# A change to a kernel

A Trainium2 kernel in Tile. Each change is traced through the code before it is run; then its result is given, and at the end why.

## The inputs

From the reference program:

~~~python
D_MODEL = 2048
BATCH = 1
SEQ = 256
DEPTH = 2
DEC_BATCH = 8
DEC_SEQ = 8
PAST_LEN = 1024
PAGE_SIZE = 128
N_META = 16
N_MIXERS = 2
N_HGRN_LAYERS = (DEPTH + 1) // 2
N_SWA_LAYERS = DEPTH // 2
HGRN_EXPAND = 128
HGRN_WIDTH = D_MODEL
HGRN_HEADS = HGRN_WIDTH // HGRN_EXPAND
HGRN_DK = HGRN_EXPAND
HGRN_DV = HGRN_WIDTH // HGRN_HEADS
HGRN_CHUNK = 64
SWA_HEAD_DIM = 64
SWA_Q_HEADS = D_MODEL // SWA_HEAD_DIM
SWA_KV_HEADS = SWA_Q_HEADS // 8
SWA_GROUP = SWA_Q_HEADS // SWA_KV_HEADS
SWA_WIDTH = SWA_Q_HEADS * SWA_HEAD_DIM
SWA_KV_WIDTH = SWA_KV_HEADS * SWA_HEAD_DIM
SWA_SCALE = SWA_HEAD_DIM ** -0.5
WINDOW = 128
SWA_BLOCK = 128
DEEPNORM_ALPHA = (2.0 * DEPTH) ** 0.25
DEEPNORM_BETA = (8.0 * DEPTH) ** -0.25
LN_EPS = 1e-5
RMS_EPS = 1e-6
kernel_name = 'hybrid_hgrn2_swa_sink_deepnorm_step'
_drawn_inputs = setup_inputs
def setup_inputs(seed: int = 0) -> dict:
    key = jax.random.key(seed)
    ks = jax.random.split(key, 16)
    nrm = jax.random.normal
    f32 = jnp.float32
    swa_in_width = 2 * SWA_WIDTH + 2 * SWA_KV_WIDTH
    return {
        'x_prompt': nrm(ks[0], (BATCH, SEQ, D_MODEL), f32),
        'x_sample': nrm(ks[1], (DEC_BATCH, DEC_SEQ, D_MODEL), f32),
        'state_hgrn': 0.5 * nrm(ks[2], (N_HGRN_LAYERS, DEC_BATCH, HGRN_HEADS, HGRN_DK, HGRN_DV), f32),
        'cache_swa_k': nrm(ks[3], (N_SWA_LAYERS, DEC_BATCH, WINDOW, SWA_KV_HEADS, SWA_HEAD_DIM), f32),
        'cache_swa_v': nrm(ks[4], (N_SWA_LAYERS, DEC_BATCH, WINDOW, SWA_KV_HEADS, SWA_HEAD_DIM), f32),
        'meta_tokens': nrm(ks[5], (N_META, D_MODEL), f32),
        'hgrn_w_in': nrm(ks[6], (N_HGRN_LAYERS, D_MODEL, 4 * HGRN_WIDTH), f32) * D_MODEL ** -0.5,
        'hgrn_lb_logits': 0.1 * nrm(ks[7], (DEPTH + 1, HGRN_WIDTH), f32),
        'hgrn_norm_w': 1.0 + 0.02 * nrm(ks[8], (N_HGRN_LAYERS, HGRN_HEADS, HGRN_DV), f32),
        'hgrn_w_out': nrm(ks[9], (N_HGRN_LAYERS, HGRN_WIDTH, D_MODEL), f32) * (HGRN_WIDTH ** -0.5 * DEEPNORM_BETA),
        'swa_w_in': nrm(ks[10], (N_SWA_LAYERS, D_MODEL, swa_in_width), f32) * D_MODEL ** -0.5,
        'swa_sinks': 0.5 * nrm(ks[11], (N_SWA_LAYERS, SWA_Q_HEADS), f32),
        'swa_w_out': nrm(ks[12], (N_SWA_LAYERS, SWA_WIDTH, D_MODEL), f32) * (SWA_WIDTH ** -0.5 * DEEPNORM_BETA),
        'ln_g': 1.0 + 0.02 * nrm(ks[13], (DEPTH, D_MODEL), f32),
        'ln_b': 0.02 * nrm(ks[14], (DEPTH, D_MODEL), f32),
    }
def setup_inputs(seed=0):
    import zlib
    import numpy as np
    out = dict(_drawn_inputs(seed))
    spreads = {}
    factors = {}
    for name, (base, spread) in spreads.items():
        noise = np.random.default_rng([zlib.crc32(name.encode()), seed]).standard_normal(out[name].shape)
        drawn = base * np.exp(spread * noise) if base else spread * noise
        out[name] = __import__('jax').numpy.asarray(drawn.astype(out[name].dtype))
    for name, factor in factors.items():
        out[name] = (out[name] * factor).astype(out[name].dtype)
    return out
~~~

## The kernel

This version passes the check below. Parts that the changes do not touch are left out, as marked.

~~~python
import math
from contextlib import ExitStack
import numpy as np
import concourse.bass as bass
import concourse.tile as tile
from concourse import mybir
from concourse.masks import make_identity
F32 = mybir.dt.float32
F32R = mybir.dt.float32r
U8 = mybir.dt.uint8
AF = mybir.ActivationFunctionType
ALU = mybir.AluOpType
AX = mybir.AxisListType
PSUM = bass.MemoryType.PSUM
P = 128
D = 2048
KT = D // P
NP = 272
NS = 64
T = NP + NS
TX = T + 2
TM = 16
TY = T - TM
H = 16
ALPHA = (2.0 * 2) ** 0.25
LN_EPS = 1e-5
RMS_EPS = 1e-6
KC = 4
NKC = KT // KC
BIG = 1e30
# ... lines 31 to 85 left out
class Stream:
    def __init__(self, env):
        self.e = env
        self.seq = []
        self.cseq = []
        self.i = 0
        self.nr = 0
        self.nc = 0
        self.nh = 0
        self.tick = 0
        self.side = []
    def add(self, tiles, kouter=False, last_first=True):
        if kouter:
            o = [(t, kc) for kc in range(NKC) for t in tiles]
            self.seq += o
            self.cseq += o
            return
        for t in tiles:
            self.cseq += [(t, kc) for kc in range(NKC)]
            ks = list(range(NKC))
            self.seq += [(t, kc) for kc in (ks[-1:] + ks[:-1] if last_first else ks)]
    def spawn(self, g, w=0):
        self.side.append([self.tick + w, g])
    def raw(self, n, eng=None):
        e = self.e
        while self.nr < min(n, len(self.cseq)):
            t, kc = self.cseq[self.nr]
            rk = t.get("rk", 2)
            if kc % rk == 0:
                r = t.get("pool", e.wraw).tile([P, rk * KC, P], F32, tag="raw", name=f"raw_{t['name']}_{kc}")
# ... lines 116 to 124 left out
    def conv_hi(self, n):
        e = self.e
        while self.nh < min(n, len(self.cseq)):
            t, kc = self.cseq[self.nh]
            self.raw(self.nh + 1)
            hi = t.get("cv", e.cv)(kc).tile([P, KC, P], F32R, tag="whi", name=f"whi_{t['name']}_{kc}")
            e.nc.scalar.copy(hi, t["raw", kc])
            t["hi", kc] = hi
            self.nh += 1
    def conv(self, n):
        e = self.e
        while self.nc < min(n, len(self.cseq)):
            t, kc = self.cseq[self.nc]
            self.conv_hi(self.nc + 1)
            lo = t.get("cv", e.cv)(kc).tile([P, KC, P], F32R, tag="wlo", name=f"wlo_{t['name']}_{kc}")
            hi = t.pop(("hi", kc))
            e.nc.vector.tensor_tensor(lo, t.pop(("raw", kc)), hi.bitcast(F32), op=ALU.subtract)
            t["hl", kc] = (hi, lo)
            self.nc += 1
    def add_rows(self, t):
        self.cseq += [(t, k) for k in range(KT)]
        self.seq += [(t, k) for k in range(KT)]
    def step(self):
        self.tick += 1
        ran = 0
        for ent in list(self.side):
            if ent[0] <= self.tick and ran < 2:
                w = next(ent[1], None)
                ran += w != 0
                if w is None:
                    self.side.remove(ent)
                else:
                    ent[0] = self.tick + max(w, 1)
    def drain(self):
        while self.side:
            self.step()
    def run(self):
        e = self.e
        nc = e.nc
        while self.i < len(self.seq):
# ... lines 165 to 175 left out
            if "ps" not in t:
                bank, tag = t.get("bank", (e.pj, "pj"))
                t["ps"] = bank.tile([P, 512], F32, tag=tag, name=f"pj_{t['name']}")
# ... lines 179 to 201 left out
def hybrid_trunk(tc, x_prompt, x_sample, state_hgrn, cache_k, cache_v, meta, w_in0, lb_logits, norm_w, w_out0,
# ... lines 203 to 209 left out
    with es:
        es.enter_context(tc.manual_schedule())
        pool = lambda name, bufs=1, **kw: es.enter_context(tc.tile_pool(name=name, bufs=bufs, **kw))
        cp = pool("const")
        xps = ExitStack()
        xp = xps.enter_context(tc.tile_pool(name="xhl", bufs=1, side="right"))
        e.wraw = pool("wraw", 4)
        e.wcv = pool("wcv", 10)
        e.cv = lambda kc: e.wcv
        e.pj = pool("pj", 3, space=PSUM)
        lv = pool("lv", 2, space=PSUM)
        mm = pool("mm", 3, space=PSUM)
        def ct(name, shape, dt=F32):
            return cp.tile(shape, dt, tag=name, name=name)
        def pm(name):
            return mm.tile([P, 512], F32, tag="mm", name=name)
        xh = [xp.tile([P, TX], F32R, tag=f"xh{k}", name=f"xh{k}") for k in range(KT)]
        xl = [xp.tile([P, TX], F32R, tag=f"xl{k}", name=f"xl{k}") for k in range(KT)]
        ident = ct("ident", [P, P])
# ... lines 229 to 233 left out
        st = Stream(e)
        def split(hi, lo, src):
            nc.scalar.copy(hi, src)
            nc.vector.tensor_tensor(lo, src, hi.bitcast(F32), op=ALU.subtract)
        oes = ExitStack()
        oh, ol = [], []
        def open_oh():
            op0 = oes.enter_context(tc.tile_pool(name="ohl0", bufs=1, side="right"))
            oh.extend(op0.tile([P, T], F32R, tag=f"oh{k}", name=f"oh{k}") for k in range(KT))
            ol.extend(op0.tile([P, T], F32R, tag=f"ol{k}", name=f"ol{k}") for k in range(KT))
        hes = ExitStack()
        hp1 = hes.enter_context(tc.tile_pool(name="hg1", bufs=1))
        hp = hes.enter_context(tc.tile_pool(name="hg2", bufs=2))
        xes = ExitStack()
        xin = xes.enter_context(tc.tile_pool(name="xin", bufs=1, side="right"))
        wst = xes.enter_context(tc.tile_pool(name="wst", bufs=9, side="right"))
        def tile_of(name, col, w, hi, lo, epi, t0=0, n=T):
            return {"name": name, "col": col, "w": w, "xh": hi, "xl": lo, "epi": epi, "t0": t0, "n": n}
        xc = {}
        def load_x(c0, parts=1):
            t = xin.tile([P, 3, 4 * P], F32, tag=f"xin{c0}", name=f"xin{c0}")
            cs = slice(c0 * P, (c0 + 4) * P)
            w = 4 * P // parts
            for o in range(0, 4 * P, w):
                nc.sync.dma_start(t[:, 0:2, o:o + w],
                                  x_prompt[0, :, c0 * P + o:c0 * P + o + w].rearrange("(j p) d -> p j d", p=P))
                if o == 0:
                    nc.sync.dma_start(t[0:64, 2, :], x_sample.rearrange("b s d -> (b s) d")[:, cs])
                    nc.sync.dma_start(t[64:80, 2, :], meta[:, cs])
            for k in range(4):
                xc[c0 + k] = t[:, :, k * P:(k + 1) * P]
        def busy(n):
            for _ in range(n):
                nc.tensor.matmul(pw[:, 0:128], ones, ones, start=True, stop=True)
        def trans_x(k, ps=None, idle=0):
            t = xc[k]
            ps = pm(f"xT{k}") if ps is None else ps
            nc.tensor.transpose(ps[:, 80:208], t[:, 0, :], ident)
            nc.tensor.transpose(ps[:, 208:336], t[:, 1, :], ident)
            busy(idle)
            nc.tensor.transpose(ps[:, 0:80], t[0:80, 2, :], ident[0:80, 0:80])
            nc.scalar.copy(xh[k][:, 0:NP], ps[:, NS:T])
            nc.scalar.copy(xh[k][:, NP:T], ps[:, 0:NS])
            nc.vector.tensor_tensor(xl[k][:, 0:NP], ps[:, NS:T], xh[k][:, 0:NP].bitcast(F32), op=ALU.subtract)
            nc.vector.tensor_tensor(xl[k][:, NP:T], ps[:, 0:NS], xh[k][:, NP:T].bitcast(F32), op=ALU.subtract)
# ... lines 279 to 281 left out
        mkf = hp1.tile([P, 1024], F32, tag="vm", name="mkf")
# ... lines 283 to 285 left out
        ready = {}
        hd = {}
        one = {}
        for nm, w in (("f", 384), ("qp", 384), ("iT", 384), ("at", 3 * 132), ("a32", 96), ("sq0", 288),
                      ("sq1", 288), ("qi0", 177), ("qi1", 177), ("w64", 72)):
            one[nm] = hp1.tile([P, w], F32, tag=nm, name=nm)
            nc.gpsimd.memset(one[nm], 1.0 if nm == "w64" else 0.0)
        kx, qx = ([], []), ([], [])
        for par in range(2):
            for q in range(1, 4):
                for l, nm, w in ((kx, "kx", 384), (qx, "qx", 384)):
                    l[par].append(hp1.tile([P, w], F32, tag=f"{nm}{q}_{par}", name=f"{nm}{q}_{par}"))
                    nc.gpsimd.memset(l[par][-1], 0.0)
        K2 = hp1.tile([P, P], F32, tag="K2", name="K2")
# ... lines 300 to 346 left out
        def padded(dst, src, func):
            func(dst[:, 0:272], src[:, 0:272])
            func(dst[:, 288:352], src[:, 272:336])
        def head_state(h):
            if h not in hd:
                hd[h] = dict(one, sq=one[f"sq{h % 2}"], qi=one[f"qi{h % 2}"])
            return hd[h]
        def epi_f(h):
            def epi(ps):
                d = head_state(h)
                f = d["f"]
                padded(f, ps, lambda o, i: nc.scalar.activation(o, i, AF.Sigmoid))
                kr = hp.tile([P, 384], F32, tag="kr", name=f"kr{h}")
                d["kr"] = kr
                def chain():
                    yield 2
                    nc.vector.tensor_scalar(f, f, oml[:, h:h + 1], lb[:, h:h + 1], op0=ALU.mult, op1=ALU.add)
                    nc.vector.tensor_scalar(kr, f, -1.0, 1.0, op0=ALU.mult, op1=ALU.add)
                st.spawn(chain())
            return epi
        def epi_q(h):
            def epi(ps):
                d = head_state(h)
                padded(d["qp"], ps, lambda o, i: nc.scalar.copy(o, i))
                st.spawn(head_chain(h))
            return epi
        def epi_i(h):
            def epi(ps):
                d = head_state(h)
                padded(d["iT"], ps, lambda o, i: nc.scalar.copy(o, i))
                ready["i", h] = True
            return epi
        def epi_g(h):
            def epi(ps):
                d = head_state(h)
                sg = hp.tile([P, T], F32, tag="sg", name=f"sg{h}", bufs=3)
                nc.scalar.activation(sg, ps, AF.Sigmoid)
                d["sg"] = sg
                def chain():
                    yield 2
                    nc.vector.tensor_tensor(sg, sg, ps, op=ALU.mult)
                    ready["g", h] = True
                st.spawn(chain())
            return epi
        def halves(t, o, m, n, second=False, b0=0):
            v = t[:, o:o + n].rearrange("p (b two m) -> p b two m", two=2, m=m)
            return v[:, b0:, 1 if second else 0, :]
# ... lines 394 to 406 left out
        def total(h, m, tot, n):
            nb = n // (2 * m)
            o = hp.tile([P, nb], F32, tag=f"tot{2 * m}", name=f"tot{h}_{2 * m}")
            tt = tot[:, 0:2 * nb].rearrange("p (b two) -> p b two", two=2)
            nc.vector.tensor_tensor(o, tt[:, :, 0], tt[:, :, 1], op=ALU.mult)
            return o
        def visit0(h, pa=None):
            if pa is not None:
                for li in range(4):
                    level(hd[h], pa, 96 * li, li)
            if 1 <= h <= H:
                wide_levels(h - 1)
            if h >= 2:
                output(h - 2)
            if 1 <= h <= H:
                d = hd[h - 1]
                d["pk"], d["pv"] = pm(f"pk{h - 1}"), pm(f"pv{h - 1}")
                for j in range(3):
                    nc.tensor.transpose(d["pk"][:, j * P:(j + 1) * P],
                                        (d["kr"] if j < 2 else d["kk"][3])[:, j * P:(j + 1) * P], ident)
                for j in range(3):
                    nc.tensor.transpose(d["pv"][:, j * P:(j + 1) * P], d["iT"][:, j * P:(j + 1) * P], ident)
            if h >= 2:
                st.spawn(normed(h - 2), 1)
        def due(h):
            return all(n < 0 or n >= H or (nm, n) in ready
                       for nm, n in (("i", h - 1), ("b", h - 1), ("at", h - 2), ("S", h - 2)))
        def level(d, pl, o, li, wide=True):
            k, q = d["kk"][min(li, 3)], d["qq"][min(li, 3)]
            for blk in range(3):
                for j in range(4 if blk < 2 else 3 if wide else 1):
                    c = blk * 128 + j * 32
                    nc.tensor.matmul(pl[32 * j:32 * j + 32, o + blk * 32:o + blk * 32 + 32], k[:, c:c + 32],
                                     q[:, c:c + 32], start=True, stop=True, tile_position=(0, 32 * j),
                                     skip_group_check=True)
        def wide_levels(h):
            d = hd[h]
            kk, qq = d["kk"], d["qq"]
            pb = d["pb"] = lv.tile([P, 512], F32, tag="lv", name=f"lv{h}_b")
# ... lines 446 to 481 left out
        def pick(d, pl, o, li, wide=True):
            a32 = d["a32"]
            m0 = li * 96
            r = 96 if wide else 32
            nc.vector.copy_predicated(a32[:, 0:64], mk[:, m0:m0 + 64], pl[:, o:o + 64])
            nc.vector.copy_predicated(a32[0:r, 64:96], mk[0:r, m0 + 64:m0 + 96], pl[0:r, o + 64:o + 96])
# ... lines 488 to 503 left out
        def head_chain(h):
# ... lines 505 to 516 left out
            fs = d["fs"] = hp.tile([P, 8], F32, tag="fs", name=f"fs{h}")
# ... lines 518 to 521 left out
            pa = lv.tile([P, 512], F32, tag="lv", name=f"lv{h}_a")
# ... lines 523 to 532 left out
            tot[16] = hp.tile([P, 17], F32, tag="tot16", name=f"tot{h}_16")
            t8v = t8[:, 0:34].rearrange("p (b two) -> p b two", two=2)
            nc.vector.tensor_tensor(tot[16], t8v[:, :, 0], t8v[:, :, 1], op=ALU.mult)
            s0 = d["s0"] = hp.tile([P, 8, P], F32, tag="s0", name=f"s0_{h}")
# ... lines 537 to 548 left out
            tot[32] = total(h, 16, tot[16], 256)
            nc.vector.tensor_scalar(qq[1][:, 271:272], q8[:, 271:272], t16, None, op0=ALU.mult)
            yield 3
            update(kk[1], qq[1], 32, tot[32], 256, kk[2], qq[2])
            nc.scalar.copy(qi[:, 144:161], qq[1][:, 255:272])
            t64 = total(h, 32, tot[32], 256)
            t128 = d["t128"] = hp.tile([P, 2], F32, tag="t128", name=f"t128_{h}")
            nc.vector.tensor_tensor(t128[:, 0:1], t64[:, 2:3], t64[:, 3:4], op=ALU.mult)
            yield 3
            k64 = kk[2]
# ... lines 559 to 563 left out
            nc.scalar.copy(qi[:, 0:64], qq[2][:, 127:191])
            ready["b", h] = True
            if h < H - 1:
                return
            yield 2
            while not due(H):
                yield 0
            yield 2
            visit0(H)
            yield 1
            attended(h)
            st.spawn(states(h), 1)
            while not due(H + 1):
                yield 0
            yield 3
            visit0(H + 1)
        def states(h):
            d = hd[h]
            pk, pv, fs, s0 = d["pk"], d["pv"], d["fs"], d["s0"]
            quick = h >= H - 2
            V = d["V"] = hp1.tile([P, 3, P], F32, tag="V", name=f"V{h}")
            K = hp1.tile([P, 2, P], F32, tag="K", name=f"K{h}")
            nc.scalar.copy(V.rearrange("p j v -> p (j v)"), pv[:, 0:384])
            nc.scalar.copy(K.rearrange("p j v -> p (j v)"), pk[:, 0:256])
            nc.scalar.copy(K2[0:16, :], pk[0:16, 256:384])
            Ks = hp1.tile([96, 2, P], F32R, tag="Ks", name=f"Ks{h}")
            Vs = hp1.tile([96, 2, P], F32R, tag="Vs", name=f"Vs{h}")
            yield 2 if quick else 4
            while h and ("ns", h - 1) not in ready:
                yield 0
            vm = hp1.tile([P, 8, P], F32R, tag="vm", name=f"vm{h}")
            for u in range(2):
                r = slice(32 + 32 * u, 64 + 32 * u)
                for t, src, again, low in ((Ks, pk, 64, 32), (Vs, pv, 32, 64)):
                    nc.scalar.copy(t[0:32, u, :], src[r, 256:384])
                    nc.scalar.copy(t[again:again + 32, u, :], src[r, 256:384])
                    nc.vector.tensor_tensor(t[low:low + 32, u, :], src[r, 256:384], t[0:32, u, :].bitcast(F32),
                                            op=ALU.subtract)
                nc.gpsimd.tensor_tensor(vm[0:96, 4 * u:4 * u + 4, :],
                                        Vs[:, u, :].bitcast(F32).unsqueeze(1).to_broadcast([96, 4, P]),
                                        cst[0:96, 0:4].unsqueeze(2).to_broadcast([96, 4, P]), op=ALU.mult)
                yield (8 if quick else 9) if u else (3 if quick else 4)
            psp = pm(f"psp{h}")
            for j, (a, v) in enumerate(((K[:, 0, :], V[:, 0, :]), (K[:, 1, :], V[:, 1, :]), (K2, V[:, 2, :]))):
                nc.tensor.matmul(psp[:, j * P:(j + 1) * P], a, v, start=True, stop=True, skip_group_check=True)
            pss = []
            for u in range(2):
                pss.append(pm(f"pss{h}_{u}"))
                nc.tensor.matmul(pss[u], Ks[:, u, :], vm[0:96, 4 * u:4 * u + 4, :].rearrange("p b v -> p (b v)"),
                                 start=True, stop=True)
            yield 1
            S = d["S"] = hp1.tile([P, 2, P], F32, tag="S", name=f"S{h}")
            nc.scalar.copy(S[:, 0, :], psp[:, 0:P])
            nc.vector.scalar_tensor_tensor(S[:, 1, :], S[:, 0, :], d["t128"][:, 0:1], psp[:, P:2 * P], op0=ALU.mult,
                                           op1=ALU.add)
            sp = hp1.tile([P, P], F32, tag="sp", name=f"sp{h}")
            nc.vector.scalar_tensor_tensor(sp, S[:, 1, :], d["t16"], psp[:, 2 * P:3 * P], op0=ALU.mult, op1=ALU.add)
            ready["S", h] = True
            nc.sync.dma_start(st_p[0, 0, h], sp)
            ns = hp1.tile([P, 8, P], F32, tag="vm", name=f"ns{h}")
            nc.gpsimd.tensor_tensor(ns, s0, fs.unsqueeze(2).to_broadcast([P, 8, P]), op=ALU.mult)
            yield 3 if quick else 6
            for u in range(2):
                nu = ns[:, 4 * u:4 * u + 4, :].rearrange("p b v -> p (b v)")
                nc.vector.tensor_tensor(nu, nu, pss[u], op=ALU.add)
            nc.sync.dma_start(st_s[0, :, h].rearrange("b k v -> k b v"), ns)
            ready["ns", h] = True
        def normed(h):
            d = hd[h]
            po = d["po"]
            ss = hp.tile([P, 4], F32, tag="ss", name=f"ss{h}")
            osc = hp1.tile([P, 3, P], F32, tag="osc", name=f"osc{h}")
            for j in range(3):
                nc.scalar.activation(osc[:, j, :], po[:, j * P:(j + 1) * P], AF.Square, accum_out=ss[:, j:j + 1])
            nc.vector.tensor_scalar(ss[:, 0:3], ss[:, 0:3], 1.0 / 128, RMS_EPS, op0=ALU.mult, op1=ALU.add)
            nc.gpsimd.tensor_tensor(ss[:, 0:3], ss[:, 0:3], mhalf[:, 0:3], op=ALU.pow)
            yield 4
            nc.vector.tensor_tensor(osc, po[:, 0:384].rearrange("p (j v) -> p j v", j=3),
                                    ss[:, 0:3].unsqueeze(2).to_broadcast([P, 3, P]), op=ALU.mult)
            yield 3
            pt = pm(f"pt{h}")
            for j in range(3):
                nc.tensor.transpose(pt[:, j * P:(j + 1) * P], osc[:, j, :], ident)
            yield 1
            og = hp1.tile([P, T], F32, tag="og", name=f"og{h}")
            sg = d["sg"]
            for o, i, n in ((0, 1, 255), (255, 368, 1), (256, 256, 16), (320, 352, 16)):
                nc.vector.scalar_tensor_tensor(og[:, o:o + n], pt[:, i:i + n], nw[:, h:h + 1], sg[:, o:o + n],
                                               op0=ALU.mult, op1=ALU.mult)
            nc.vector.scalar_tensor_tensor(
                og[:, 272:320].rearrange("p (j w) -> p j w", w=24),
                pt[:, 288:352].rearrange("p (j w) -> p j w", w=32)[:, :, 0:24], nw[:, h:h + 1],
                sg[:, 272:320].rearrange("p (j w) -> p j w", w=24), op0=ALU.mult, op1=ALU.mult)
            split(oh[h], ol[h], og)
        tiles = {}
# ... lines 659 to 666 left out
        st.add(first, kouter=True)
        st.add([tiles[nm, h] for h in range(1, H) for nm in "fqgi"])
# ... lines 669 to 679 left out
        trans_x(1, lv.tile([P, 512], F32, tag="lv", name="xT1"))
# ... lines 681 to 683 left out
        def before(kc):
            if not started:
                started.append(1)
                st.spawn(prologue())
# ... lines 688 to 692 left out
        def epi_z(j):
            def epi(ps):
                if "z2" not in zst:
                    st.drain()
                    hes.close()
                    zp = zes.enter_context(tc.tile_pool(name="z", bufs=1))
                    zst["z2"] = zes.enter_context(tc.tile_pool(name="z2", bufs=2))
                    for nm in ("mean", "m2"):
                        zst[nm] = zp.tile([P, T], F32, tag=nm, name=nm)
                st.spawn(z_chain(j, ps))
            return epi
        def z_chain(j, ps):
            z = zst["z2"].tile([P, T], F32, tag="z", name=f"z{j}")
            zg = zst["z2"].tile([P, TX], F32, tag="zg", name=f"zg{j}")
# ... lines 707 to 717 left out
            else:
                dl = zst["z2"].tile([P, T], F32, tag="dl", name=f"dl{j}")
# ... lines 720 to 732 left out
        def ln_stats():
# ... lines 734 to 739 left out
            dev = zst["z2"].tile([P, T], F32, tag="dl", name="dev")
# ... lines 741 to 756 left out
            for j, (o, n) in enumerate(blks):
                dgs.append(zst["z2"].tile([P, P], F32, tag=f"dg{j}", name=f"dg{j}", bufs=1))
# ... lines 759 to 766 left out
        def unfold(dst, ps, n0, n, name, eng=None):
            gb = L["un"].tile([P, 2], F32, tag="gb", name=f"gb_{name}")
            u = L["un"].tile([P, T], F32, tag="un", name=f"un_{name}")
            yield 1
            nc.scalar.copy(gb, ps[:, n:n + 2])
            yield 2
            nc.vector.scalar_tensor_tensor(u[:, 0:n], nmb[:, n0:n0 + n], gb[:, 0:1], ps[:, 0:n], op0=ALU.mult,
                                           op1=ALU.add)
            (eng or nc.vector).tensor_tensor(u[:, 0:n], u[:, 0:n], rbc[:, n0:n0 + n], op=ALU.mult)
            yield 3 if eng is None else 5
            nc.scalar.activation(dst, u[:, 0:n], AF.Identity, bias=gb[:, 1:2])
            yield 3
# ... lines 779 to 782 left out
        L = {"att": 0, "ngate": 0, "nq": 0}
        def open_l1():
            lp = res.enter_context(tc.tile_pool(name="l1", bufs=1, side="right"))
            L["gp"] = res.enter_context(tc.tile_pool(name="l1g", bufs=6, side="right"))
            L["un"] = res.enter_context(tc.tile_pool(name="un", bufs=2, side="right"))
            L["oT"] = lp.tile([P, KT, TY], F32, tag="oT", name="oT")
            ap1 = aes.enter_context(tc.tile_pool(name="a1", bufs=1))
            L["a1"] = ap1
            L["ap"] = aes.enter_context(tc.tile_pool(name="a2", bufs=2))
            L["cst"] = ap1.tile([P, 1056], F32, tag="masks", name="masks")
            nc.gpsimd.dma_start(L["cst"], consts[:, 8:1064])
            for nm, shape in (("vm1", [P, 256]), ("vm2", [P, 256]), ("vm0", [P, 2, 256]), ("vs", [P, 2, 256]),
                              ("km2", [P, 256]), ("ks", [NS, 256]),
                              ("sk", [P, 32]), ("sks", [P, 8])):
                L[nm] = ap1.tile(shape, F32, tag=nm, name=nm)
            for q in range(2):
                L["t2", q] = ap1.tile([P, 384], F32, tag=f"t2_{q}", name=f"t2_{q}")
# ... lines 800 to 803 left out
            for q in range(4):
                for nm in ("kzh", "kzl"):
                    L[nm, q] = ap1.tile([P, NP + 16], F32R, tag=f"{nm}{q}", name=f"{nm}{q}")
                L["knz", q] = ap1.tile([P, NS], F32, tag=f"knz{q}", name=f"knz{q}")
                L["qs", q] = ap1.tile([P, 8, 4, 8], F32, tag=f"qs{q}", name=f"qs{q}")
            for q in range(2):
                L["kzs", q] = ap1.tile([P, 4, P], F32, tag=f"kzs{q}", name=f"kzs{q}")
        def epi_k(i):
            def epi(ps):
# ... lines 813 to 817 left out
                kT = L["ap"].tile([P, T], F32, tag="kT", name=f"kT{i}")
                ksw = L["ap"].tile([P, T], F32, tag="ksw", name=f"ksw{i}")
# ... lines 820 to 827 left out
                    def spread(src, u, half):
                        q, r = 2 * i + u, slice(64 * half, 64 * half + 64)
                        for o, k, n in ((0, 0, NP),) if half else ((0, 16, 128), (128, 0, 16), (144, 144, 128)):
                            split(L["kzh", q][r, o:o + n], L["kzl", q][r, o:o + n], src[r, k:k + n])
                        nc.gpsimd.tensor_copy(L["knz", q][r, :], src[r, NP:T])
# ... lines 833 to 845 left out
        def out_cache(dp, ds, cache, a, b):
            nc.sync.dma_start(dp[0, 0].rearrange("s h d -> s (h d)"), a)
            nc.sync.dma_start(ds[0, :, 0:120].rearrange("b s h d -> b (s h d)"),
                              cache[0, :, 8:128].rearrange("b s h d -> b (s h d)"))
            for bb in range(8):
                nc.sync.dma_start(ds[0, bb, 120:128].rearrange("s h d -> s (h d)"), b[8 * bb:8 * bb + 8, :])
        def epi_v(i):
            def epi(ps):
                vT = L["ap"].tile([P, T], F32, tag="kT", name=f"vT{i}")
                def chain():
                    yield from unfold(vT, ps, 0, T, f"v{i}")
                    v0 = L["ap"].tile([P, 4, 16], F32, tag="v0", name=f"v0_{i}", bufs=1)
# ... lines 858 to 865 left out
                    v2 = L["ap"].tile([P, P], F32, tag="v2", name=f"v2_{i}", bufs=1)
# ... lines 867 to 882 left out
        def epi_qq(j):
            def epi(ps):
                L["att"] = 1
                st.spawn(query_chain(j, ps))
            return epi
# ... lines 888 to 903 left out
        def query_chain(j, pq):
            q = j // 4
            ap = L["ap"]
            qf = ap.tile([P, TY], F32, tag="qf", name=f"qf{j}")
            yield from unfold(qf, pq, TM, TY, f"q{j}")
            qh = ap.tile([P, 256], F32R, tag="qh", name=f"qh{j}", bufs=2)
            ql = ap.tile([P, 256], F32R, tag="ql", name=f"ql{j}", bufs=2)
# ... lines 911 to 931 left out
        def visit(n, qq=None):
# ... lines 933 to 938 left out
            if n < KT:
                qh, ql = qq
                kh, kl = L["kzh", n // 4], L["kzl", n // 4]
                pa = [lv.tile([P, 512], F32, tag="lv", name=f"s{c}{n}") for c in "ab"]
                for own in range(2):
                    t0 = 0 if own == 0 else 128
                    for i, (a, b) in enumerate(((ql, kh), (qh, kl), (qh, kh))):
                        for h in range(2):
                            r = halves2[h]
# ... lines 948 to 953 left out
                            nc.tensor.matmul(pa[h][:, o:o + w], a[r, t0:t0 + 128], ks, start=i == 0,
                                             stop=i == 2, tile_position=(64 * h, 0), skip_group_check=True)
            j = n - 1
            if 0 <= j < KT:
                sm = L["p", j]
                p1, p2 = pm(f"p1_{j}"), pm(f"p2_{j}")
                for h in range(2):
                    nc.tensor.transpose(p1[:, 256 * h:256 * h + 128], sm[:, 256 + 160 * h:384 + 160 * h], ident)
                    nc.tensor.transpose(p1[:, 256 * h + 128:256 * h + 256], sm[:, 544 * h:544 * h + 128], ident)
                for h in range(2):
                    nc.tensor.transpose(p2[:, 128 * h:128 * h + 128], sm[:, 544 * h + 128:544 * h + 256], ident)
                nc.tensor.transpose(p2[0:32, 256:384], sm[:, 384:416], ident)
            px = None
            for kind in ("keys", "trans"):
                if kind in todo:
                    q, u = todo[kind]
                    px = e.pj.tile([P, 512], F32, tag="pj", name=f"{'ck' if kind == 'keys' else 'st'}{q}_{u}")
                    if kind == "keys":
                        cd = L["cd", u]
                        for i in range(4):
                            nc.tensor.transpose(px[:, 128 * i:128 * i + 128], cd[:, i].rearrange("p h d -> p (h d)"),
                                                ident)
                    else:
                        for i in range(3):
                            nc.tensor.transpose(px[:, 128 * i:128 * i + 128],
                                                L["sp", q, u][:, 128 * i:128 * i + 128], ident)
            po = None
            j2 = n - 2
            if j2 >= 0:
                po = pm(f"ao{j2}")
            if 0 <= j2 < KT:
                vs = slice(64 * (j2 // 4), 64 * (j2 // 4) + 64)
                t1, t2 = L["t1", j2], L["t2", j2 % 2]
                for v in ("vm1", "vm2", "vm0"):
                    for h in range(2):
                        o, w, l, t = {"vm1": (0, 256, L[v], t1[:, 256 * h:256 * h + 256]),
                                      "vm2": (128, 128, L[v], t2[:, 128 * h:128 * h + 128]),
                                      "vm0": (0, 128, L["vm0"][:, h], t2[:, 256:384])}[v]
                        nc.tensor.matmul(po[halves2[h], o:o + w], l[:, vs], t, start=v == "vm1", stop=v != "vm1",
                                         tile_position=(0, 64 * h), skip_group_check=True)
            if "out" in todo:
                q, u = todo["out"]
                vs = slice(64 * q, 64 * q + 64)
                ts, cv = L["ts"], L["cv", u]
                for h in range(2):
                    nc.tensor.matmul(po[halves2[h], 256:384], L["vs"][:, h, vs], ts[:, 128:256], start=True,
                                     stop=False, tile_position=(0, 64 * h), skip_group_check=True)
                for i in range(4):
                    for h in range(2):
                        c = 256 * h + 32 * i
                        nc.tensor.matmul(po[halves2[h], 256 + 32 * i:288 + 32 * i], cv[:, i, :], ts[:, c:c + 32],
                                         start=False, stop=i == 3, tile_position=(0, 64 * h), skip_group_check=True)
            yield 1
            if n < KT:
                g = softmax_chain(n, pa)
                st.spawn(g, next(g))
            if 0 <= j < KT:
                t1 = ap.tile([P, 512], F32, tag="t1", name=f"t1_{j}")
                t2 = L["t2", j % 2]
                L["t1", j] = t1
                nc.scalar.copy(t1, p1)
                nc.scalar.copy(t2[:, 0:256], p2[:, 0:256])
                nc.scalar.copy(t2[0:32, 256:384], p2[0:32, 256:384])
            if "keys" in todo:
                q, u = todo["keys"]
                nc.scalar.copy(L["kzs", u].rearrange("p b k -> p (b k)"), px)
            if 0 <= j2 < KT:
                nc.scalar.copy(L["oT"][:, j2, 0:256], po[:, 0:256])
            if "trans" in todo:
                ts = ap.tile([P, 384], F32, tag="ts", name=f"ts{n}", bufs=1)
                L["ts"] = ts
                nc.scalar.copy(ts, px[:, 0:384])
            if "out" in todo:
                yield 2
                q, u = todo["out"]
                nc.vector.tensor_copy(
                    L["oT"][:, 4 * q:4 * q + 4, 256 + 32 * u:288 + 32 * u].rearrange("p j (b t) -> p j b t", t=8),
                    po[:, 256:384].rearrange("p (b j t) -> p j b t", j=4, t=8))
            if "load" in todo:
                yield 1 if "out" in todo else 3
                q, u = todo["load"]
                cd = ap.tile([P, 4, 2, 64], F32, tag="cd", name=f"cd{q}_{u}")
                for half in range(2):
                    nc.sync.dma_start(cd[:, :, half, :],
                                      cache_k[0, 4 * u:4 * u + 4, :, q, :].rearrange("b s d -> s b d"))
                cv = ap.tile([P, 4, 64], F32, tag="cv", name=f"cv{q}_{u}")
# ... lines 1040 to 1044 left out
        def softmax_chain(n, pa):
            ap = L["ap"]
            sm = ap.tile([P, 1088], F32, tag="sm", name=f"sm{n}")
            stat = ap.tile([P, 16], F32, tag="stat", name=f"stat{n}")
            for h in range(2):
                m0 = 0 if h else 656
                nc.vector.scalar_tensor_tensor(sm[:, 400 * h:400 * h + 400], pa[h][:, 0:400], 0.125,
                                               L["cst"][:, m0:m0 + 400], op0=ALU.mult, op1=ALU.add)
            nc.vector.tensor_reduce(stat[:, 0:2], sm[:, 256:544].rearrange("p (h k) -> p h k", h=2), axis=AX.X,
                                    op=ALU.max)
            nc.vector.tensor_reduce(stat[:, 2:4], sm.rearrange("p (h k) -> p h k", h=2)[:, :, 0:256], axis=AX.X,
                                    op=ALU.max)
            sink4 = ap.tile([P, 2, 2], F32, tag="sink4", name=f"sink4_{n}")
            nc.gpsimd.tensor_copy(sink4, L["sk"][:, 2 * n:2 * n + 2].unsqueeze(1).to_broadcast([P, 2, 2]))
            parts = [sm[:, 256:400], sm[:, 400:544], sm[:, 0:256], sm[:, 544:800]]
            yield from softmax(stat, parts, sink4.rearrange("p a h -> p (a h)"))
            L["p", n] = sm
        def sample_scores(q, u):
            ap = L["ap"]
            knz, qs = L["knz", q], L["qs", q]
            ps = [lv.tile([P, 512], F32, tag="lv", name=f"ss{c}{q}_{u}") for c in "ab"]
# ... lines 1066 to 1074 left out
            sm = ap.tile([P, 384], F32, tag="sms", name=f"sms{q}_{u}")
            stat = ap.tile([P, 16], F32, tag="stats", name=f"stats{q}_{u}")
# ... lines 1077 to 1081 left out
            def rest():
                yield from softmax(stat, [sm[:, 192 * h:192 * h + 192] for h in range(2)],
                                   L["sks"][:, 2 * q:2 * q + 2])
                L["sp", q, u] = sm
            st.spawn(rest())
        def epi_gg(j):
            def epi(ps):
                g = L["gp"].tile([P, TY], F32, tag="g", name=f"g1_{j}")
                def chain():
# ... lines 1091 to 1093 left out
                    if "oh1" not in L:
                        aes.close()
                        op1 = les.enter_context(tc.tile_pool(name="ohl1", bufs=1))
                        L["gs"] = res.enter_context(tc.tile_pool(name="gs", bufs=2, side="right"))
                        L["oh1"] = [op1.tile([P, 384], F32R, tag=f"ph{k}", name=f"ph{k}") for k in range(KT)]
                        L["ol1"] = [op1.tile([P, TY], F32R, tag=f"pl{k}", name=f"pl{k}") for k in range(KT)]
                    sg = L["gs"].tile([P, TY], F32, tag="gsig", name=f"gsig{j}")
                    nc.scalar.activation(sg, g, AF.Sigmoid)
                    nc.vector.tensor_tensor(g, g, L["oT"][:, j, :], op=ALU.mult)
# ... lines 1103 to 1115 left out
        Y = {"n": 0}
        LT = KT - 4
        def residuals(tiles, pause):
            for j in tiles:
# ... lines 1120 to 1123 left out
                r = Y["p1"].tile([P, 384 if late else TY], F32, tag="resl" if late else "res", name=f"res{j}")
# ... lines 1125 to 1136 left out
        def opening():
# ... lines 1138 to 1140 left out
            yp = yes.enter_context(tc.tile_pool(name="y", bufs=1))
            Y["p2"] = yes.enter_context(tc.tile_pool(name="y2", bufs=3))
            for nm, shape in (("bn", [P, 3, LT, 6]), ("ag", [P, 3, 15]), ("mv", [P, 3, 2]), ("nm", [P, 3]),
                              ("rs", [P, 3]), ("nr", [P, 1]), ("zs", [P, D // 2]), ("z", [P, 2, D])):
                Y[nm] = yp.tile(shape, F32, tag=f"y{nm}", name=f"y{nm}")
# ... lines 1146 to 1165 left out
            Y["cv"] = yes.enter_context(tc.tile_pool(name="wcx", bufs=6, side="right"))
            yl = yes.enter_context(tc.tile_pool(name="ygb", bufs=1, side="right"))
            for nm, src in (("g", ln_g), ("b", ln_b)):
                t = Y[nm] = yl.tile([P, D], F32, tag=f"y{nm}", name=f"y{nm}")
# ... lines 1170 to 1173 left out
                t = Y[nm + "s"] = yl.tile([P, D // 2], F32, tag=f"y{nm}s", name=f"y{nm}s")
# ... lines 1175 to 1180 left out
        def epi_y(j):
            def epi(ps):
                while "z" not in Y:
                    st.step()
                def chain():
                    yield 1 + 4 * j if j < 3 else 1
                    z = Y["p2"].tile([P, 3 * P], F32, tag="z1", name=f"z1_{j}")
# ... lines 1188 to 1215 left out
        def block(t, k, b):
            hi, lo = (x.rearrange("p k c -> p (k c)") for x in t["hl", k])
            oh, ol = L["oh1"][k], L["ol1"][k]
            cs = slice(128 * b, 128 * b + 128)
            pairs = [(oh, lo), (oh, hi)] if b == 2 else [(oh, lo), (ol, hi), (oh, hi)]
            for i, (x, w) in enumerate(pairs):
                nc.tensor.matmul(t["ps", b], x[:, cs], w, start=k == 0 and i == 0,
                                 stop=k == KT - 1 and i == len(pairs) - 1)
                if i != 1:
                    st.step()
        def rows(t, k):
            if k == 0:
                for b, (pool_, tag) in enumerate(((lv, "lv"), (lv, "lv"), (mm, "mm"))):
                    t["ps", b] = pool_.tile([P, 512], F32, tag=tag, name=f"yr{b}")
# ... lines 1230 to 1242 left out
        def moments(b, n):
            mv, rs, nm = Y["mv"][:, b, :], Y["rs"][:, b:b + 1], Y["nm"][:, b:b + 1]
            nc.vector.bn_aggr(mv, Y["ag"][:, b, 0:n])
            nc.gpsimd.tensor_tensor(rs, mv[:, 1:2], mhalf[:, 0:1], op=ALU.pow)
            nc.vector.tensor_scalar(nm, mv[:, 0:1], -1.0, None, op0=ALU.mult)
            return rs, nm
        def centred(z, g, nm):
            nc.vector.scalar_tensor_tensor(z, z, nm, g, op0=ALU.add, op1=ALU.mult)
        def scaled(z, b, rs):
            nc.vector.scalar_tensor_tensor(z, z, rs, b, op0=ALU.mult, op1=ALU.add)
# ... lines 1253 to 1305 left out
        def before_y(kc):
            while not gated:
                st.step()
            if "p1" not in Y:
                Y["p1"] = yes.enter_context(tc.tile_pool(name="y1", bufs=4))
                st.spawn(residuals(range(LT), 0))
                st.spawn(residuals(range(LT, KT), 14))
                st.spawn(opening())
            for t in yt:
                t["xh"], t["xl"] = gated["xh"], gated["xl"]
# ... lines 1316 to 1322 left out
_INS = ['x_prompt', 'x_sample', 'state_hgrn', 'cache_swa_k', 'cache_swa_v', 'meta_tokens', 'hgrn_w_in',
        'hgrn_lb_logits', 'hgrn_norm_w', 'hgrn_w_out', 'swa_w_in', 'swa_sinks', 'swa_w_out', 'ln_g', 'ln_b']
_OUTS = [((1, 256, 2048), 'float32'), ((8, 8, 2048), 'float32'), ((1, 1, 16, 128, 128), 'float32'),
         ((1, 8, 16, 128, 128), 'float32'), ((1, 1, 128, 4, 64), 'float32'), ((1, 1, 128, 4, 64), 'float32'),
         ((1, 8, 128, 4, 64), 'float32'), ((1, 8, 128, 4, 64), 'float32')]
def _sink_rows(s):
    p = np.arange(P)
    cols = [8 * (c // 2) + 2 * ((p // 8) % 4) + c % 2 for c in range(8)]
    return np.ascontiguousarray(s[0][np.stack(cols, 1)])
def kernel(**inputs):
# ... lines 1333 to 1338 left out
    for name, a in vals:
        arrays[f"in_{name}_dram"] = a
        args.append(nc.dram_tensor(f"in_{name}_dram", a.shape, mybir.dt.from_np(a.dtype), kind="ExternalInput").ap())
    for i, (shape, dtype) in enumerate(_OUTS):
        dt = mybir.dt.from_np(np.dtype(dtype))
        args.append(nc.dram_tensor(f"out_{i}_dram", shape, dt, kind="ExternalOutput").ap())
# ... lines 1345 to 1349 left out
~~~

## The check

Each version is built for the chip and then run in the instruction-level simulator with its race detector on. The run must end, and the outputs must be finite and agree with the reference within bounds. A version can fail by a data race, a semaphore race, a deadlock, NaN or inf, wrong values, a read of memory that it has not written, or a refusal by the build. The simulator fills memory that was never written with NaN and refuses most reads of bytes that still belong to an earlier tile. Tile gives a tile its slot at its first write; tiles of one tag take their slots in the order in which the code first writes them, while other ready work may be reordered; a deadlock over slots is found when the kernel is built.

## Change 1, to the kernel above

~~~diff
--- before.py
+++ after.py
@@ -427,7 +427,7 @@
                 for j in range(3):
                     nc.tensor.transpose(d["pv"][:, j * P:(j + 1) * P], d["iT"][:, j * P:(j + 1) * P], ident)
             if h >= 2:
-                st.spawn(normed(h - 2), 1)
+                st.spawn(normed(h - 2), 6 if h == H else 1)
         def due(h):
             return all(n < 0 or n >= H or (nm, n) in ready
                        for nm, n in (("i", h - 1), ("b", h - 1), ("at", h - 2), ("S", h - 2)))
@@ -565,7 +565,6 @@
             ready["b", h] = True
             if h < H - 1:
                 return
-            yield 2
             while not due(H):
                 yield 0
             yield 2
@@ -575,7 +574,7 @@
             st.spawn(states(h), 1)
             while not due(H + 1):
                 yield 0
-            yield 3
+            yield 4
             visit0(H + 1)
         def states(h):
             d = hd[h]
@@ -588,7 +587,28 @@
             nc.scalar.copy(K2[0:16, :], pk[0:16, 256:384])
             Ks = hp1.tile([96, 2, P], F32R, tag="Ks", name=f"Ks{h}")
             Vs = hp1.tile([96, 2, P], F32R, tag="Vs", name=f"Vs{h}")
-            yield 2 if quick else 4
+            psp = []
+            def behind_chunks():
+                psp.append(pm(f"psp{h}"))
+                for j, (a, v) in enumerate(((K[:, 0, :], V[:, 0, :]), (K[:, 1, :], V[:, 1, :]), (K2, V[:, 2, :]))):
+                    nc.tensor.matmul(psp[0][:, j * P:(j + 1) * P], a, v, start=True, stop=True, skip_group_check=True)
+            def evicted():
+                S = d["S"] = hp1.tile([P, 2, P], F32, tag="S", name=f"S{h}")
+                nc.scalar.copy(S[:, 0, :], psp[0][:, 0:P])
+                nc.vector.scalar_tensor_tensor(S[:, 1, :], S[:, 0, :], d["t128"][:, 0:1], psp[0][:, P:2 * P],
+                                               op0=ALU.mult, op1=ALU.add)
+                sp = d["sp"] = hp1.tile([P, P], F32, tag="sp", name=f"sp{h}")
+                nc.vector.scalar_tensor_tensor(sp, S[:, 1, :], d["t16"], psp[0][:, 2 * P:3 * P], op0=ALU.mult,
+                                               op1=ALU.add)
+                ready["S", h] = True
+            if quick:
+                yield 4
+                behind_chunks()
+                yield 1
+                evicted()
+                yield 2
+            else:
+                yield 13
             while h and ("ns", h - 1) not in ready:
                 yield 0
             vm = hp1.tile([P, 8, P], F32R, tag="vm", name=f"vm{h}")
@@ -602,30 +622,25 @@
                 nc.gpsimd.tensor_tensor(vm[0:96, 4 * u:4 * u + 4, :],
                                         Vs[:, u, :].bitcast(F32).unsqueeze(1).to_broadcast([96, 4, P]),
                                         cst[0:96, 0:4].unsqueeze(2).to_broadcast([96, 4, P]), op=ALU.mult)
-                yield (8 if quick else 9) if u else (3 if quick else 4)
-            psp = pm(f"psp{h}")
-            for j, (a, v) in enumerate(((K[:, 0, :], V[:, 0, :]), (K[:, 1, :], V[:, 1, :]), (K2, V[:, 2, :]))):
-                nc.tensor.matmul(psp[:, j * P:(j + 1) * P], a, v, start=True, stop=True, skip_group_check=True)
+                yield (9 if quick else 11) if u else (3 if quick else 5)
+            if not quick:
+                behind_chunks()
             pss = []
             for u in range(2):
                 pss.append(pm(f"pss{h}_{u}"))
                 nc.tensor.matmul(pss[u], Ks[:, u, :], vm[0:96, 4 * u:4 * u + 4, :].rearrange("p b v -> p (b v)"),
                                  start=True, stop=True)
             yield 1
-            S = d["S"] = hp1.tile([P, 2, P], F32, tag="S", name=f"S{h}")
-            nc.scalar.copy(S[:, 0, :], psp[:, 0:P])
-            nc.vector.scalar_tensor_tensor(S[:, 1, :], S[:, 0, :], d["t128"][:, 0:1], psp[:, P:2 * P], op0=ALU.mult,
-                                           op1=ALU.add)
-            sp = hp1.tile([P, P], F32, tag="sp", name=f"sp{h}")
-            nc.vector.scalar_tensor_tensor(sp, S[:, 1, :], d["t16"], psp[:, 2 * P:3 * P], op0=ALU.mult, op1=ALU.add)
-            ready["S", h] = True
-            nc.sync.dma_start(st_p[0, 0, h], sp)
+            if not quick:
+                evicted()
             ns = hp1.tile([P, 8, P], F32, tag="vm", name=f"ns{h}")
             nc.gpsimd.tensor_tensor(ns, s0, fs.unsqueeze(2).to_broadcast([P, 8, P]), op=ALU.mult)
-            yield 3 if quick else 6
+            yield 6
             for u in range(2):
                 nu = ns[:, 4 * u:4 * u + 4, :].rearrange("p b v -> p (b v)")
                 nc.vector.tensor_tensor(nu, nu, pss[u], op=ALU.add)
+            yield 3
+            nc.sync.dma_start(st_p[0, 0, h], d["sp"])
             nc.sync.dma_start(st_s[0, :, h].rearrange("b k v -> k b v"), ns)
             ready["ns", h] = True
         def normed(h):
@@ -640,7 +655,7 @@
             yield 4
             nc.vector.tensor_tensor(osc, po[:, 0:384].rearrange("p (j v) -> p j v", j=3),
                                     ss[:, 0:3].unsqueeze(2).to_broadcast([P, 3, P]), op=ALU.mult)
-            yield 3
+            yield 4
             pt = pm(f"pt{h}")
             for j in range(3):
                 nc.tensor.transpose(pt[:, j * P:(j + 1) * P], osc[:, j, :], ident)
@@ -953,30 +968,6 @@
                                 o, w, ks = 144, 256, b[r, 16:272]
                             nc.tensor.matmul(pa[h][:, o:o + w], a[r, t0:t0 + 128], ks, start=i == 0,
                                              stop=i == 2, tile_position=(64 * h, 0), skip_group_check=True)
-            j = n - 1
-            if 0 <= j < KT:
-                sm = L["p", j]
-                p1, p2 = pm(f"p1_{j}"), pm(f"p2_{j}")
-                for h in range(2):
-                    nc.tensor.transpose(p1[:, 256 * h:256 * h + 128], sm[:, 256 + 160 * h:384 + 160 * h], ident)
-                    nc.tensor.transpose(p1[:, 256 * h + 128:256 * h + 256], sm[:, 544 * h:544 * h + 128], ident)
-                for h in range(2):
-                    nc.tensor.transpose(p2[:, 128 * h:128 * h + 128], sm[:, 544 * h + 128:544 * h + 256], ident)
-                nc.tensor.transpose(p2[0:32, 256:384], sm[:, 384:416], ident)
-            px = None
-            for kind in ("keys", "trans"):
-                if kind in todo:
-                    q, u = todo[kind]
-                    px = e.pj.tile([P, 512], F32, tag="pj", name=f"{'ck' if kind == 'keys' else 'st'}{q}_{u}")
-                    if kind == "keys":
-                        cd = L["cd", u]
-                        for i in range(4):
-                            nc.tensor.transpose(px[:, 128 * i:128 * i + 128], cd[:, i].rearrange("p h d -> p (h d)"),
-                                                ident)
-                    else:
-                        for i in range(3):
-                            nc.tensor.transpose(px[:, 128 * i:128 * i + 128],
-                                                L["sp", q, u][:, 128 * i:128 * i + 128], ident)
             po = None
             j2 = n - 2
             if j2 >= 0:
@@ -1003,10 +994,36 @@
                         c = 256 * h + 32 * i
                         nc.tensor.matmul(po[halves2[h], 256 + 32 * i:288 + 32 * i], cv[:, i, :], ts[:, c:c + 32],
                                          start=False, stop=i == 3, tile_position=(0, 64 * h), skip_group_check=True)
+            j = n - 1
+            if 0 <= j < KT:
+                sm = L["p", j]
+                p1, p2 = pm(f"p1_{j}"), pm(f"p2_{j}")
+                for h in range(2):
+                    nc.tensor.transpose(p1[:, 256 * h:256 * h + 128], sm[:, 256 + 160 * h:384 + 160 * h], ident)
+                    nc.tensor.transpose(p1[:, 256 * h + 128:256 * h + 256], sm[:, 544 * h:544 * h + 128], ident)
+                for h in range(2):
+                    nc.tensor.transpose(p2[:, 128 * h:128 * h + 128], sm[:, 544 * h + 128:544 * h + 256], ident)
+                nc.tensor.transpose(p2[0:32, 256:384], sm[:, 384:416], ident)
+            px = None
+            for kind in ("keys", "trans"):
+                if kind in todo:
+                    q, u = todo[kind]
+                    px = e.pj.tile([P, 512], F32, tag="pj", name=f"{'ck' if kind == 'keys' else 'st'}{q}_{u}")
+                    if kind == "keys":
+                        cd = L["cd", u]
+                        for i in range(4):
+                            nc.tensor.transpose(px[:, 128 * i:128 * i + 128], cd[:, i].rearrange("p h d -> p (h d)"),
+                                                ident)
+                    else:
+                        for i in range(3):
+                            nc.tensor.transpose(px[:, 128 * i:128 * i + 128],
+                                                L["sp", q, u][:, 128 * i:128 * i + 128], ident)
             yield 1
             if n < KT:
                 g = softmax_chain(n, pa)
                 st.spawn(g, next(g))
+            if 0 <= j2 < KT:
+                nc.scalar.copy(L["oT"][:, j2, 0:256], po[:, 0:256])
             if 0 <= j < KT:
                 t1 = ap.tile([P, 512], F32, tag="t1", name=f"t1_{j}")
                 t2 = L["t2", j % 2]
@@ -1017,8 +1034,6 @@
             if "keys" in todo:
                 q, u = todo["keys"]
                 nc.scalar.copy(L["kzs", u].rearrange("p b k -> p (b k)"), px)
-            if 0 <= j2 < KT:
-                nc.scalar.copy(L["oT"][:, j2, 0:256], po[:, 0:256])
             if "trans" in todo:
                 ts = ap.tile([P, 384], F32, tag="ts", name=f"ts{n}", bufs=1)
                 L["ts"] = ts
~~~

### Trace

1. Hunks in order.
   - `visit0`: `normed(14)` starts 6 ticks after the visit when `h == H`, otherwise 1.
   - `head_chain`: the `yield 2` before `due(H)` is gone, and the `yield 3` before `visit0(H + 1)` becomes 4.
   - `states`: `psp` (tag "mm", PSUM, 3 slots), `S` and `sp` move into closures. Heads 14 and 15 run them before the `vm` work. The `st_p` DMA moves to the end, and the delays change.
   - `normed`: one more tick before `pt` (tag "mm").
   - `visit`, layer 1: the `po` matmuls come before the `p1`/`p2`/`px` transposes, and the copy of `po` to `oT` comes before the `t1` copies.

2. Names in `states`. `psp` is now a list; `behind_chunks` appends the tile before `evicted` reads `psp[0]`. `K`, `V` and `K2` are written by `nc.scalar.copy` in the opening part, ahead of both uses. `d["sp"]` is assigned in `evicted` before the DMA reads it, on both paths. The key "sp" is not among the names of `one` (f, qp, iT, at, a32, sq, qi, w64), so it shadows nothing. All these names resolve.

3. Operands. The `psp` matmuls take F32 SBUF operands and write 128-column pieces of a 2 KiB bank, as before. `evicted` has one PSUM tensor per Vector instruction (`psp[0]`) with `S` in SBUF, which respects the Trainium skill's limit of one PSUM tensor input (PSUM page). GpSimd still touches only SBUF. Shapes are unchanged.

4. Does early `evicted` read `d["t128"]` or `d["t16"]` before they are written? `t128` is written in `head_chain(h)` before `ready["b", h] = True`, and `due(h + 1)` asks for ("b", h). `states(15)` is spawned after `visit0(H)`. `t16` is used in the same chain at `qq[1][:, 271:272]`, ahead of "b". Both exist by then.

5. `sp` has one slot (hp1). Does `sp14` get written before the DMA of `sp13` is issued? The gate `while h and ("ns", h - 1) not in ready` now stands after the early `evicted`, so it no longer guards this. Count with T14 as the tick of `visit0(14)`, taking a start at +3: 13 gives +16, 5 gives +21, 11 gives +32, 1 gives +33, 6 gives +39, 3 gives +42, where `sp13` leaves. `sp14` is written about 8 ticks after `visit0(15)`. The order holds if a head takes more than about 34 ticks. The stream's step rate is in the left-out part of `run`. `visit0(15)` needs ("S", 13), set at +33, so `evicted` for head 14 comes no earlier than roughly +41 even then. That leaves at most a narrow overlap, and only if heads are that short.

6. The same for `sp15`. `states(14)` ends at about T15+32 (3+4+1+2+3+9+1+6+3). `visit0(16)` must wait for ("i", 15), and the i tile is last of "fqgi", two tiles after `epi_q(15)` spawned the chain. `sp15` is then written 7 ticks after `visit0(16)`. If an overlap did arise, Tile would still hold the later write until the earlier DMA released the slot, so stale data is excluded; only a wait cycle could hurt. The printed lines do not show one.

7. `S` has one slot too. `S14` may be written only after `S13` is read. `output(13)` runs in `visit0(15)`, before `states(14)` starts. Likewise `output(14)` in `visit0(16)` precedes `S15`. This is ordered in the code.

8. The "mm" slots in `states(14)`. `pk14` and `pv14` hold two until u=1. If `po13` holds the third, it is last read by `osc` at T15+1+4 = +5; `psp14` comes at about +7 and is read at +8. `pt13` comes at +9 and takes the slot psp left. Three slots suffice.

9. The "mm" slots in `states(15)`. With T16 the visit, `normed(14)` begins at +6 and reads `po14` last at +10. `states(15)` starts at +2 and writes `psp15` at +6, reading it on Vector at +7. If `po14` is an mm tile, then po14, pk15, pv15 and psp15 make four live tiles for three slots. `psp15` would wait for `osc`, which the code writes on Vector after the `psp15` reads. Kept order would close a cycle; reordering of ready work would break it. The `output` line that allocates `po` is left out, so this cannot be settled. In the tail no `pa` is passed, so `lv` has a free bank there, which an allocation for the last heads could use. The question stays open.

10. The rest of the tail. `S15` is ready at +7, the chain sees it at +8 and runs `visit0(17)` at +12. `psp15` is already read and `pk15`/`pv15` are read last at about +12. `pt14` comes at +14 and is drained at +15. The two `pss15` come at about +21, as does `pt15` (13+4+4). These fit three slots, and all reads precede reuse.

11. The non-quick path. `psp`, `pss0` and `pss1` come together at +32. `pt` was drained at about +10 and `pk`/`pv` at +21, so three banks are free. `ns` takes the "vm" slot after the `pss` matmuls read `vm`, as before, and the next `vm` waits for ("ns", h - 1).

12. `st_p` now goes out after the `nu` additions; it reads `sp`, which nothing overwrites before its release. The output location is unchanged.

13. Layer 1. `po` reads `L["t1", j2]` and `t2` of parity n-2, both written in visit n-1. This visit writes `t2` of parity n-1, a different tile. For "out", `L["ts"]` is the earlier tile, because the new `ts` is written after `yield 1`. The mm order becomes po, p1, p2, three tiles. The scalar copy of `po` moves ahead with it, while the "out" columns are still read by Vector afterwards. The start flags inside the bank keep their order, so has_written behaves as before.

14. Removing `yield 2` before `due(H)` only polls sooner; `due(H)` still demands "i", "b", "at" and "S". No wait on data is lost.

15. Weighing. No printed line gives a race, an unwritten read or a wrong value. The riskiest access is `psp15` in the mm pool while `po14` waits for the delayed `normed(14)`. The deciding allocation is unseen, so a slot deadlock is the leading possible fault but not a certain one. The forecast is a pass, with that reservation.

Verdict before the run: it passes the check (chance of passing: 63 in 100).

### Result

The version deadlocked.

~~~text
DeadlockException: Deadlock detected!
Tile psp15_8473 (needed by I-8474, InstMatmult from kernel.py::594) is waiting for a slot of tag 'mm' of pool 'mm' (bufs=3); all of that tag's slots are held by pk15_8417, po14_8399, pv15_8418.
Tile ns14_8494 (needed by I-8495, InstTensorTensor from kernel.py::637) is waiting for a slot of tag 'vm' of pool 'hg1' (bufs=1); all of that tag's slots are held by vm14_8338.
Tile raw_z4_0_8499 (needed by I-8500, InstDMACopy from kernel.py::121) is waiting for a slot of tag 'raw' of pool 'wraw' (bufs=4); all of that tag's slots are held by raw_z0_2_8085, raw_z1_2_8107, raw_z2_2_8216, raw_z3_2_8274.
If the tiles on a line above must be live at the same time, raise bufs= for their tag or give some of them another tag.
  line 1360, in kernel: with tile.TileContext(nc) as tc:
~~~

## Trying a fix

Step 9 found it: psp15 (I-8474) waits while po14, pk15 and pv15 hold all three "mm" slots. The 6-tick start of normed(14) sets it off. ns14 (I-8495) shows states(14) unfinished; its two pss14 tiles need slots too, so visit0(16) must also wait for ("ns", 14).

~~~diff
--- before.py
+++ after.py
@@ -428,5 +428,5 @@
                     nc.tensor.transpose(d["pv"][:, j * P:(j + 1) * P], d["iT"][:, j * P:(j + 1) * P], ident)
             if h >= 2:
-                st.spawn(normed(h - 2), 6 if h == H else 1)
+                st.spawn(normed(h - 2), 1)
         def due(h):
             return all(n < 0 or n >= H or (nm, n) in ready
@@ -566,5 +566,5 @@
             if h < H - 1:
                 return
-            while not due(H):
+            while not due(H) or ("ns", H - 2) not in ready:
                 yield 0
             yield 2
~~~

Counted from visit0(16), osc reads po14 at +5 and psp15 comes at +6, so three slots suffice. The gate removes a hidden second cycle: pss14_0 and pss14_1 beside pk15 and pv15 would make four, with both additions coded before the last pk15 reads. New risks are a one-tick margin that the two-per-tick limit could eat, and a later tail, which the left-out layer-0 output code likely waits for. A pass is more likely than not. Chance of passing: 79 in 100.

The patched version passed the check.

The run confirms that both edits together pass; neither was run alone, and the patched version was not run on a chip. The patch cures the fault for the check. It gives up the later start of `normed(14)` and the early `visit0(16)`. "must also wait for ("ns", 14)" is too strong for the "mm" slots: before the change a flag set after the pss14 matmuls sufficed. That layer-0 output code "likely waits" was a guess at left-out lines.

## Why change 1 failed

The rule, from the slot rules under "The check" and the message: a slot must be releasable without work ordered behind its waiter. Before the change, `normed(14)` started one tick after the visit, and `ready["S", 14]` was set after the pss14 matmuls, so `due(16)` kept the next visit's tiles behind them. Moving that line into the early `evicted()` removed the second protection. The first went because `normed(14)` starts later and the psp15 matmuls come earlier, at +6 where the old delays gave about +15: both together put psp15 ahead of the last read of po14 at +10.

On a chip. The build stops while the instructions are being ordered, so no program exists and nothing reaches a chip.

The trace in hindsight. Step 9 had the right ticks and then left the cycle open, hoping that reordering or a free `lv` bank would break it. Step 8 had already supposed po13 in "mm", and `es.enter_context(tc.manual_schedule())` is printed, so reordering was a weak thing to rely on.

Step 14 is false: "No wait on data is lost". `due(H)` still names ("S", 14), but the change moves the line that sets it. It used to imply that the pss matmuls and the Ks/Vs copies had been issued; now it is set at about T15+8, while pss14 comes at +22.

Step 6 let ("i", 15) stand in for that lost wait without showing that it comes late enough. Step 10 counted only `states(15)` and `normed`, leaving out the unfinished `states(14)`. Steps 5 and 6 left a narrow doubt about `sp`. For step 6 it was real: the message puts psp15 ahead of ns14, `sp15` is written one tick after psp15, and the `sp14` DMA is issued nine ticks after ns14, so the code writes `sp15` first. In the patched version ("ns", 14) orders the `sp14` DMA before `sp15`.

To carry over. When a change moves the line that sets a ready flag earlier, list everything the old position also guaranteed, and recount the slots with the previous head's chain still unfinished. When a reader is delayed, check that its tile's slot is not needed by work issued ahead of it.
